# Deferring the low-half splits of the h3 tiles by one tile on the vector engine

A Trainium2 kernel in raw Bass, reviewed for correctness before it was run.

## The reference

~~~python
import jax, jax.numpy as jnp
from jax import lax
import numpy as np
D_MODEL = 1024
BATCH = 1
SEQ = 1024
DEPTH = 1
D_CONV = D_MODEL
CONV_A_WIDTH = 31
D_RNN = 1536
N_RNN_HEADS = 16
RNN_HEAD_DIM = D_RNN // N_RNN_HEADS
CONV_B_WIDTH = 4
LRU_C = 8.0
D_FF = 4 * D_MODEL
EPS = 1e-6
SPLITS = (D_CONV, D_CONV, D_RNN, D_RNN, D_MODEL, D_MODEL)
D_IN = sum(SPLITS)
def rms_norm(x, g):
    xf = x.astype(jnp.float32)
    y = xf * lax.rsqrt(jnp.mean(xf * xf, axis=-1, keepdims=True) + EPS)
    return (y * g.astype(jnp.float32)).astype(x.dtype)
def layer_norm(x, g, b):
    xf = x.astype(jnp.float32)
    mu = jnp.mean(xf, axis=-1, keepdims=True)
    xc = xf - mu
    y = xc * lax.rsqrt(jnp.mean(xc * xc, axis=-1, keepdims=True) + EPS)
    return (y * g.astype(jnp.float32) + b.astype(jnp.float32)).astype(x.dtype)
def causal_depthwise_conv(u, w, b):
    k = w.shape[0]
    y = lax.conv_general_dilated(
        u, w[:, None, :].astype(u.dtype), window_strides=(1,), padding=[(k - 1, 0)],
        dimension_numbers=("NWC", "WIO", "NWC"), feature_group_count=u.shape[-1])
    return y + b
def block_diag_linear(x, w, b):
    bsz, s, c = x.shape
    xh = x.reshape(bsz, s, N_RNN_HEADS, RNN_HEAD_DIM)
    y = jnp.einsum("bshi,hij->bshj", xh, w).reshape(bsz, s, c)
    return y + b
def rg_lru(x, w_a, b_a, w_x, b_x, lam):
    s = x.shape[1]
    r = jax.nn.sigmoid(block_diag_linear(x, w_a, b_a).astype(jnp.float32))
    i = jax.nn.sigmoid(block_diag_linear(x, w_x, b_x).astype(jnp.float32))
    log_a = -LRU_C * r * jax.nn.softplus(-lam.astype(jnp.float32))
    a = jnp.exp(log_a)
    mult = jnp.sqrt(-jnp.expm1(2.0 * log_a))
    is_start = (jnp.arange(s) == 0)[None, :, None]
    mult = jnp.where(is_start, 1.0, mult)
    bterm = mult * i * x.astype(jnp.float32)
    def combine(left, right):
        a_l, b_l = left
        a_r, b_r = right
        return a_r * a_l, a_r * b_l + b_r
    _, h = lax.associative_scan(combine, (a, bterm), axis=1)
    return h.astype(x.dtype)
def first_inputs(seed: int = 0) -> dict:
    key = jax.random.key(seed)
    ks = jax.random.split(key, 32)
    f32 = jnp.float32
    L = DEPTH
    def nrm(k, shape, scale):
        return jax.random.normal(k, shape, f32) * scale
    x = jax.random.normal(ks[0], (BATCH, SEQ, D_MODEL), f32)
    g_mix = 1.0 + nrm(ks[1], (L, D_MODEL), 0.02)
    w_in = nrm(ks[2], (L, D_MODEL, D_IN), D_MODEL ** -0.5)
    b_in = nrm(ks[3], (L, D_IN), 0.02)
    conv_a_w = nrm(ks[4], (L, CONV_A_WIDTH, D_CONV), CONV_A_WIDTH ** -0.5)
    conv_a_b = nrm(ks[5], (L, D_CONV), 0.02)
    ln_g = 1.0 + nrm(ks[6], (L, D_CONV), 0.02)
    ln_b = nrm(ks[7], (L, D_CONV), 0.02)
    w_a_out = nrm(ks[8], (L, D_CONV, D_MODEL), D_CONV ** -0.5)
    conv_b_w = nrm(ks[9], (L, CONV_B_WIDTH, D_RNN), CONV_B_WIDTH ** -0.5)
    conv_b_b = nrm(ks[10], (L, D_RNN), 0.02)
    w_rg_a = nrm(ks[11], (L, N_RNN_HEADS, RNN_HEAD_DIM, RNN_HEAD_DIM), RNN_HEAD_DIM ** -0.5)
    b_rg_a = nrm(ks[12], (L, D_RNN), 0.02)
    w_rg_x = nrm(ks[13], (L, N_RNN_HEADS, RNN_HEAD_DIM, RNN_HEAD_DIM), RNN_HEAD_DIM ** -0.5)
    b_rg_x = nrm(ks[14], (L, D_RNN), 0.02)
    a0 = jax.random.uniform(ks[15], (L, D_RNN), f32, 0.9, 0.999)
    s0 = a0 ** (1.0 / LRU_C)
    lam = jnp.log(s0) - jnp.log1p(-s0)
    w_b_out = nrm(ks[16], (L, D_RNN, D_MODEL), D_RNN ** -0.5)
    w_o = nrm(ks[17], (L, D_MODEL, D_MODEL), D_MODEL ** -0.5)
    g_mlp = 1.0 + nrm(ks[18], (L, D_MODEL), 0.02)
    w_1 = nrm(ks[19], (L, D_MODEL, D_FF), D_MODEL ** -0.5)
    w_2 = nrm(ks[20], (L, D_FF, D_MODEL), D_FF ** -0.5)
    g_final = 1.0 + nrm(ks[21], (D_MODEL,), 0.02)
    return {"x": x, "g_mix": g_mix, "w_in": w_in, "b_in": b_in,
            "conv_a_w": conv_a_w, "conv_a_b": conv_a_b, "ln_g": ln_g, "ln_b": ln_b,
            "w_a_out": w_a_out, "conv_b_w": conv_b_w, "conv_b_b": conv_b_b,
            "w_rg_a": w_rg_a, "b_rg_a": b_rg_a, "w_rg_x": w_rg_x, "b_rg_x": b_rg_x,
            "lam": lam, "w_b_out": w_b_out, "w_o": w_o, "g_mlp": g_mlp,
            "w_1": w_1, "w_2": w_2, "g_final": g_final}
def first_block(x, g_mix, w_in, b_in, conv_a_w, conv_a_b, ln_g, ln_b, w_a_out,
              conv_b_w, conv_b_b, w_rg_a, b_rg_a, w_rg_x, b_rg_x, lam, w_b_out,
              w_o, g_mlp, w_1, w_2, g_final):
    cuts = np.cumsum(SPLITS)[:-1].tolist()
    for l in range(DEPTH):
        h = rms_norm(x, g_mix[l])
        z = jnp.einsum("bsd,de->bse", h, w_in[l]) + b_in[l]
        va, ga, xb, gb, sa, sb = jnp.split(z, cuts, axis=-1)
        u = va * jax.nn.sigmoid(ga)
        u = causal_depthwise_conv(u, conv_a_w[l], conv_a_b[l])
        u = jax.nn.silu(layer_norm(u, ln_g[l], ln_b[l]))
        y_a = jnp.einsum("bsc,cd->bsd", u, w_a_out[l])
        v = causal_depthwise_conv(xb, conv_b_w[l], conv_b_b[l])
        v = rg_lru(v, w_rg_a[l], b_rg_a[l], w_rg_x[l], b_rg_x[l], lam[l])
        y_b = jnp.einsum("bsc,cd->bsd", v * jax.nn.gelu(gb), w_b_out[l])
        m = jax.nn.sigmoid(sa) * y_a + jax.nn.sigmoid(sb) * y_b
        x = x + jnp.einsum("bsd,de->bse", m, w_o[l])
        h = rms_norm(x, g_mlp[l])
        f = jnp.square(jax.nn.relu(jnp.einsum("bsd,df->bsf", h, w_1[l])))
        x = x + jnp.einsum("bsf,fd->bsd", f, w_2[l])
    return rms_norm(x, g_final)
CHUNK = 64
GROUP_W = 512
N_GROUPS = 3
D_MIX = N_GROUPS * GROUP_W
H_A = 4
DH_A = GROUP_W // H_A
CONV_K = 4
POOL_WINDOWS = (2, 4, 8, 16)
N_POOL = len(POOL_WINDOWS)
DC_B = GROUP_W // N_POOL
H_C = 4
DH_C = GROUP_W // H_C
N_MEM = 256
_SIZES = (2 * GROUP_W, GROUP_W, GROUP_W, GROUP_W, 2 * H_A, GROUP_W, GROUP_W, GROUP_W, GROUP_W)
N_IN = sum(_SIZES)
_OFFS = tuple(int(v) for v in np.cumsum(_SIZES)[:-1])
def rmsnorm(x, g):
    xf = x.astype(jnp.float32)
    y = xf * lax.rsqrt(jnp.mean(xf * xf, axis=-1, keepdims=True) + EPS)
    return (y * g.astype(jnp.float32)).astype(x.dtype)
def causal_dwconv(x, w, b):
    S = x.shape[1]
    xp = jnp.pad(x, ((0, 0), (CONV_K - 1, 0), (0, 0)))
    return b + sum(xp[:, j:j + S] * w[j] for j in range(CONV_K))
def mlstm_chunkwise(q, k, v, ig, logf):
    B, S, H, D = q.shape
    NC, L = S // CHUNK, CHUNK
    to_c = lambda a: a.reshape(B, NC, L, H, D).transpose(0, 3, 1, 2, 4)
    q, k, v = to_c(q), to_c(k), to_c(v)
    ig = ig.reshape(B, NC, L, H).transpose(0, 3, 1, 2)
    logf = logf.reshape(B, NC, L, H).transpose(0, 3, 1, 2)
    b = jnp.cumsum(logf, axis=-1)
    bL = b[..., -1]
    g = bL[..., None] - b + ig
    gmax = jnp.max(g, axis=-1)
    w = jnp.exp(g - gmax[..., None])
    kv_loc = jnp.einsum('bhcld,bhcle->bhcde', k * w[..., None], v)
    n_loc = jnp.einsum('bhcld,bhcl->bhcd', k, w)
    def step(carry, inp):
        C, n, m = carry
        kv_c, n_c, bL_c, gmax_c = inp
        m_new = jnp.maximum(bL_c + m, gmax_c)
        a = jnp.exp(bL_c + m - m_new)
        bc = jnp.exp(gmax_c - m_new)
        C_new = a[..., None, None] * C + bc[..., None, None] * kv_c
        n_new = a[..., None] * n + bc[..., None] * n_c
        return (C_new, n_new, m_new), (C, n, m)
    init = (jnp.zeros((B, H, D, D), jnp.float32), jnp.zeros((B, H, D), jnp.float32),
            jnp.zeros((B, H), jnp.float32))
    mv = lambda a: jnp.moveaxis(a, 2, 0)
    _, (C_prev, n_prev, m_prev) = lax.scan(step, init, (mv(kv_loc), mv(n_loc), mv(bL), mv(gmax)))
    C_prev = jnp.moveaxis(C_prev, 0, 2)
    n_prev = jnp.moveaxis(n_prev, 0, 2)
    m_prev = jnp.moveaxis(m_prev, 0, 2)
    causal = jnp.tril(jnp.ones((L, L), dtype=bool))
    dmat = jnp.where(causal, b[..., :, None] - b[..., None, :] + ig[..., None, :], -jnp.inf)
    inter = b + m_prev[..., None]
    m_t = jnp.maximum(inter, jnp.max(dmat, axis=-1))
    s = jnp.einsum('bhcld,bhcsd->bhcls', q, k) * jnp.exp(dmat - m_t[..., None])
    a_t = jnp.exp(inter - m_t)
    num = a_t[..., None] * jnp.einsum('bhcld,bhcde->bhcle', q, C_prev) + jnp.einsum('bhcls,bhcse->bhcle', s, v)
    den = a_t * jnp.einsum('bhcld,bhcd->bhcl', q, n_prev) + jnp.sum(s, axis=-1)
    h = num / jnp.maximum(jnp.abs(den), jnp.exp(-m_t))[..., None]
    return h.transpose(0, 2, 3, 1, 4).reshape(B, S, H, D)
def mlstm_branch(qk_raw, v, o, ig, fg, conv_w, conv_b, norm_g):
    B, S, _ = v.shape
    f32 = jnp.float32
    qk = jax.nn.silu(causal_dwconv(qk_raw, conv_w, conv_b))
    q, k = jnp.split(qk, 2, axis=-1)
    q = q.astype(f32).reshape(B, S, H_A, DH_A)
    k = k.astype(f32).reshape(B, S, H_A, DH_A) * (DH_A ** -0.5)
    vh = v.astype(f32).reshape(B, S, H_A, DH_A)
    h = mlstm_chunkwise(q, k, vh, ig.astype(f32), jax.nn.log_sigmoid(fg.astype(f32)))
    h = jax.nn.sigmoid(o.astype(f32)).reshape(B, S, H_A, DH_A) * h
    h = h * lax.rsqrt(jnp.mean(h * h, axis=-1, keepdims=True) + EPS)
    h = h * norm_g.astype(f32).reshape(H_A, DH_A)
    return h.reshape(B, S, GROUP_W).astype(v.dtype)
def pool_branch(u, w, scale):
    B, S, _ = u.shape
    uf = u.astype(jnp.float32).reshape(B, S, N_POOL, DC_B)
    cs = jnp.cumsum(uf, axis=1)
    t1 = jnp.arange(1, S + 1, dtype=jnp.float32)
    pooled = []
    for gi, win in enumerate(POOL_WINDOWS):
        c = cs[:, :, gi]
        lo = jnp.pad(c, ((0, 0), (win, 0), (0, 0)))[:, :S]
        cnt = jnp.minimum(t1, float(win))[None, :, None]
        pooled.append((c - lo) / cnt)
    p = (jnp.stack(pooled, axis=2) - uf).astype(u.dtype)
    y = jnp.einsum('bsgc,gcd->bsgd', p, w).reshape(B, S, GROUP_W)
    return y * scale
def mem_attn_branch(qc, mem, mem_norm_g, w_kv):
    B, S, _ = qc.shape
    mn = rmsnorm(mem, mem_norm_g)
    kv = mn @ w_kv
    km, vm = jnp.split(kv, 2, axis=-1)
    km = km.reshape(B, N_MEM, H_C, DH_C)
    vm = vm.reshape(B, N_MEM, H_C, DH_C)
    q = qc.reshape(B, S, H_C, DH_C)
    s = jnp.einsum('bshd,bmhd->bhsm', q, km).astype(jnp.float32) * (DH_C ** -0.5)
    p = jax.nn.softmax(s, axis=-1).astype(vm.dtype)
    return jnp.einsum('bhsm,bmhd->bshd', p, vm).reshape(B, S, GROUP_W)
def second_inputs(seed: int = 0) -> dict:
    key = jax.random.key(seed)
    ks = jax.random.split(key, 16)
    nrm = jax.random.normal
    f32 = jnp.float32
    x = nrm(ks[0], (BATCH, SEQ, D_MODEL), f32)
    mem = nrm(ks[1], (BATCH, N_MEM, D_MODEL), f32)
    norm_g = 1.0 + 0.1 * nrm(ks[2], (DEPTH, D_MODEL), f32)
    w_in = nrm(ks[3], (DEPTH, D_MODEL, N_IN), f32) * D_MODEL ** -0.5
    b_i = 0.1 * nrm(ks[4], (DEPTH, H_A), f32)
    b_f = jnp.linspace(3.0, 6.0, H_A, dtype=f32)[None, :] + 0.1 * nrm(ks[5], (DEPTH, H_A), f32)
    b_gates = jnp.concatenate([b_i, b_f], axis=-1)
    conv_w = nrm(ks[6], (DEPTH, CONV_K, 2 * GROUP_W), f32) * CONV_K ** -0.5
    conv_b = 0.02 * nrm(ks[7], (DEPTH, 2 * GROUP_W), f32)
    mlstm_norm_g = 1.0 + 0.1 * nrm(ks[8], (DEPTH, GROUP_W), f32)
    pool_w = nrm(ks[9], (DEPTH, N_POOL, DC_B, DC_B), f32) * DC_B ** -0.5
    pool_scale = 1.0 + 0.1 * nrm(ks[10], (DEPTH, GROUP_W), f32)
    mem_norm_g = 1.0 + 0.1 * nrm(ks[11], (DEPTH, D_MODEL), f32)
    w_mem_kv = nrm(ks[12], (DEPTH, D_MODEL, 2 * GROUP_W), f32) * D_MODEL ** -0.5
    w_out = nrm(ks[13], (DEPTH, D_MIX, D_MODEL), f32) * D_MIX ** -0.5
    final_norm_g = 1.0 + 0.1 * nrm(ks[14], (D_MODEL,), f32)
    return {"x": x, "mem": mem, "norm_g": norm_g, "w_in": w_in, "b_gates": b_gates,
            "conv_w": conv_w, "conv_b": conv_b, "mlstm_norm_g": mlstm_norm_g,
            "pool_w": pool_w, "pool_scale": pool_scale, "mem_norm_g": mem_norm_g,
            "w_mem_kv": w_mem_kv, "w_out": w_out, "final_norm_g": final_norm_g}
def second_block(x, mem, norm_g, w_in, b_gates, conv_w, conv_b, mlstm_norm_g, pool_w, pool_scale,
              mem_norm_g, w_mem_kv, w_out, final_norm_g):
    for l in range(DEPTH):
        h = rmsnorm(x, norm_g[l])
        proj = h @ w_in[l]
        qk_raw, v, o, z_a, gates, u, z_b, qc, z_c = jnp.split(proj, _OFFS, axis=-1)
        gates = gates + b_gates[l]
        ig, fg = gates[..., :H_A], gates[..., H_A:]
        y_a = mlstm_branch(qk_raw, v, o, ig, fg, conv_w[l], conv_b[l], mlstm_norm_g[l]) * jax.nn.silu(z_a)
        y_b = pool_branch(u, pool_w[l], pool_scale[l]) * jax.nn.silu(z_b)
        y_c = mem_attn_branch(qc, mem, mem_norm_g[l], w_mem_kv[l]) * jax.nn.silu(z_c)
        x = x + jnp.concatenate([y_a, y_b, y_c], axis=-1) @ w_out[l]
    return rmsnorm(x, final_norm_g)
def setup_inputs(seed=0):
    out = dict(first_inputs(seed))
    for name, value in second_inputs(seed + 1).items():
        if name != "x":
            out[name + "_2"] = value
    return out
def reference(
    x, g_mix, w_in, b_in, conv_a_w, conv_a_b, ln_g, ln_b, w_a_out, conv_b_w, conv_b_b, w_rg_a,
    b_rg_a, w_rg_x, b_rg_x, lam, w_b_out, w_o, g_mlp, w_1, w_2, g_final, mem_2, norm_g_2,
    w_in_2, b_gates_2, conv_w_2, conv_b_2, mlstm_norm_g_2, pool_w_2, pool_scale_2, mem_norm_g_2,
    w_mem_kv_2, w_out_2, final_norm_g_2,
):
    x = first_block(
        x, g_mix, w_in, b_in, conv_a_w, conv_a_b, ln_g, ln_b, w_a_out, conv_b_w, conv_b_b,
        w_rg_a, b_rg_a, w_rg_x, b_rg_x, lam, w_b_out, w_o, g_mlp, w_1, w_2, g_final,
    )
    return second_block(
        x, mem_2, norm_g_2, w_in_2, b_gates_2, conv_w_2, conv_b_2, mlstm_norm_g_2, pool_w_2,
        pool_scale_2, mem_norm_g_2, w_mem_kv_2, w_out_2, final_norm_g_2,
    )
_drawn_inputs = setup_inputs
def setup_inputs(seed=0):
    import zlib
    import numpy as np
    out = dict(_drawn_inputs(seed))
    spreads = {}
    factors = {'g_mix': 4.681,
     'conv_a_b': 3.622,
     'ln_g': 16.255,
     'ln_b': 26.858,
     'b_rg_a': 8.0,
     'b_rg_x': 8.0,
     'g_mlp': 3.041,
     'conv_b_2': 40.015,
     'mem_norm_g_2': 8.0,
     'mlstm_norm_g_2': 4.378,
     'pool_scale_2': 4.824}
    for name, (base, spread) in spreads.items():
        noise = np.random.default_rng([zlib.crc32(name.encode()), seed]).standard_normal(out[name].shape)
        drawn = base * np.exp(spread * noise) if base else spread * noise
        out[name] = __import__('jax').numpy.asarray(drawn.astype(out[name].dtype))
    for name, factor in factors.items():
        out[name] = (out[name] * factor).astype(out[name].dtype)
    return out
~~~

## The kernel before

This version passed the check below.

Parts that the change does not touch are left out, as marked.

~~~python
import concourse.bass as bass
from concourse import mybir
from contextlib import ExitStack
F32 = mybir.dt.float32
F32R = mybir.dt.float32r
ALU = mybir.AluOpType
ACT = mybir.ActivationFunctionType
P = 128
HALF = 512
KB = 1024
SEQ = 1024
D = 1024
D_RNN = 1536
HEADS, HEAD = 16, 96
TAPS_A, TAPS_B = 31, 4
D_FF = 4096
EPS = 1e-6
LRU_C = 8.0
GROUP = 512
HD = 128
NH = GROUP // HD
TAPS_C = 4
N_MEM = 256
WINDOWS = (2, 4, 8, 16)
NT = SEQ // P
DT = D // P
BIG = 3.0e38
Z_VA, Z_GA, Z_XB, Z_GB, Z_SA, Z_SB = 0, D, 2 * D, 2 * D + D_RNN, 2 * D + 2 * D_RNN, 3 * D + 2 * D_RNN
Y_QK, Y_V, Y_O, Y_ZA = 0, 2 * GROUP, 3 * GROUP, 4 * GROUP
Y_G = 5 * GROUP
Y_U = Y_G + 2 * NH
Y_ZB, Y_QC, Y_ZC = Y_U + GROUP, Y_U + 2 * GROUP, Y_U + 3 * GROUP
PARAMS = [("g_mix", 8), ("b_in", 56), ("conv_a_b", 8), ("ln_g", 8), ("ln_b", 8), ("conv_b_b", 12),
# ... lines 34 to 36 left out
ROWS = sum(n for _, n in PARAMS)
assert ROWS == 4 * P
NG, GT = D_RNN // (3 * P), 3
NR = D_RNN // P
PAIRS = [(0, 0), (1, 0), (0, 1), (1, 1), (2, 1), (1, 2), (2, 2)]
FC = D_FF // D
NM = N_MEM // P
NP, PAIR = NT // 2, 2 * P
PAD_A, PAD_B, PAD_C, PAD_U = TAPS_A - 1, TAPS_B - 1, TAPS_C - 1, 16
SCALE = float(HD) ** -0.5
# ... lines 47 to 85 left out
def build_program(nc, A, out):
    ctx = ExitStack()
    with ctx:
# ... lines 89 to 126 left out
        C = lambda name, j: par[:, offsets[name] + j:offsets[name] + j + 1]
        CH = lambda name, j: parh[:, offsets[name] + j:offsets[name] + j + 1]
        banks = [ctx.enter_context(nc.psum_tensor(f"bank{i}", [P, HALF], F32)) for i in range(8)]
# ... lines 130 to 137 left out
        def need(key, src, row0, kt, col0, cols):
            piece = src[row0:row0 + kt * P, col0:col0 + cols].rearrange("(k p) c -> p k c", p=P)
            number[key] = len(blocks)
            blocks.append(([((0, cols), piece)], kt, cols))
        def need_rnn(kind, col, g, t):
            need((kind, g, t), w_in, 0, DT, col + (g * GT + t) * P, P)
# ... lines 144 to 146 left out
        EARLY, STAGED = 2, 5
        MIX = [("ya", 0), ("ya", 1), ("ya", 2), ("sa", 5), ("ya", 3), ("sa", 6), ("ya", 4), ("sa", 7), ("ya", 5), ("ya", 6), ("ya", 7)]
        FIRST = [("xb", 0, 0), ("gb", 0, 0), ("gb", 0, 1)]
# ... lines 150 to 176 left out
        KV_AT = {5: (0, 1), 6: tuple(range(2, 2 * NH))}
# ... lines 178 to 191 left out
        number["gates"] = number["gates",] = len(blocks)
        blocks.append(([((0, NH), gate_cols(Y_G)), ((32, 32 + NH), gate_cols(Y_G + NH))], DT, P))
        for g in range(NH + 1):
            if g < NH:
# ... lines 196 to 231 left out
        for name, rows in PARAMS:
# ... lines 233 to 236 left out
            while done < rows:
                r = offsets[name] + done
                n = min(rows - done, P - r % P)
                row_pieces[r // P].append((rows_in[r // P][r % P:r % P + n, :], flat_rows[done:done + n, :]))
                done += n
        h = pair("h", "h", 0, DT)
# ... lines 243 to 248 left out
        G = [sb(f"gelu{t}", "g", o + 4096 * t, [P, SEQ]) for t in range(GT)]; o += 4096 * GT
# ... lines 250 to 260 left out
        KEPT = DT - 2
        acc = [sb(f"acc{n}", "g", o + 4096 * n, [P, SEQ]) for n in range(2)]; o += 2 * 4096
        u_in = [sb(f"u_in{n}", "g", o + 4224 * n, [P, PAD_A + SEQ + 2]) for n in range(2)]
        uc_dram = nc.dram_tensor("uc_dram", (KEPT, P, SEQ), F32).ap()
# ... lines 265 to 270 left out
        mx = pair("mx", "h", 0, DT)
        x1 = [sb(f"x1_{j}", "y", 4096 * j, [P, SEQ]) for j in range(DT)]
        xcols = [sb(f"xcols{n}", "g", 64 * KB + 2048 * n, [P, NT // 2, P]) for n in range(2)]
        squares = [sb(f"squares{n}", "g", 68 * KB + 2048 * n, [P, HALF]) for n in range(2)]
# ... lines 275 to 277 left out
        ff = pair("ff", "h", 0, DT)
        GG, GF2 = small[:, 64:72], gcol[:, :].rearrange("p (j n) -> p j n", n=2)
        g_final, norm_g = (par[:, offsets[n]:offsets[n] + DT] for n in ("g_final", "norm_g_2"))
        mem_in = sb("mem_in", "g", 24 * KB, [P, NM, D])
# ... lines 282 to 287 left out
        y1_row = sb("y1_row", "g", 53 * KB, [P, SEQ])
        tmp2 = [sb(f"tmp_2_{n}", "g", 73 * KB + 2048 * n, [P, HALF]) for n in range(4)]
        h3 = pair("h3", "h", 0, DT)
        y1 = x1
        row = [sb(f"row{n}", "g", (57 + 4 * n if n < 4 else 81) * KB, [P, SEQ]) for n in range(5)]
        R = lambda n: row[n][0:NH, :]
# ... lines 294 to 296 left out
        rows_dram = nc.dram_tensor("rows_dram", (2, NH, SEQ), F32).ap()
        mp_dram = nc.dram_tensor("mp_dram", (NH, NT), F32).ap()
        sz_dram = nc.dram_tensor("sz_dram", (NH, P, SEQ), F32).ap()
# ... lines 300 to 337 left out
        SA_AT_SQUARE, SA_AT_SILU = [11, 15], [(0, 0), (0, 4), (0, 8)]
# ... lines 339 to 344 left out
        points = Points({n: ctx.enter_context(nc.semaphore(n)) for n in signals}
                        | {f"{n}_landed": ctx.enter_context(nc.semaphore(f"{n}_landed")) for n in landings})
# ... lines 347 to 468 left out
        def tensor(pe):
# ... lines 470 to 674 left out
            w.wait_ge(*at("r12", 0))
            spread(8, 0, "h3_scale")
            def tiles_together(keys, half, right, right_name, middle=None):
                together = [bank(*key, half) for key in keys]
                for n in range(DT):
# ... lines 680 to 687 left out
                    if middle and n == 4:
                        middle()
            tiles_together([("gates",), ("u", 0)], 0, h3, "h3", lambda: stat_sums(1))
            ring.names, ring.turn = ring.names + [("x1_var", 0), ("stat", 1)], 6
            block_product(number["u", 1], ("u", 1, 0), h3, "h3", 0, used=False)
            w.wait_ge(*at("r12", 1))
            spread(8, 1, "h3_scale")
            for half in range(2):
                spread(0, half, "y1_scale")
            tiles_together([("gates",), ("u", 0), ("u", 1)], 1, h3, "h3")
            def pool_product(g):
                k = number["pw", g]
# ... lines 700 to 706 left out
            for g in range(NH):
                block(("zb", g), h3, "h3")
                pool_product(g)
                if g + 2 < NH:
                    block(("u", g + 2), h3, "h3")
            b = bank("x_turn")
            w.wait_ge(*at("x_row"))
# ... lines 714 to 718 left out
            for g in range(NH):
                block(("qc", g), h3, "h3")
                for tp in range(NT // 2):
                    b = bank("scores", g, tp)
# ... lines 723 to 727 left out
                    last.then_inc(*up("pe_done", ("scores", g, tp)))
                block(("zc", g), h3, "h3")
                for tp in range(NT // 2):
                    b = bank("pt", g, tp)
# ... lines 732 to 745 left out
            for j in range(2 * NH):
                block(("qk", j), h3, "h3")
            for g in range(NH):
                block(("v", g), h3, "h3")
                w.wait_ge(*at("v_copy", g, 1))
                for half in range(2):
# ... lines 752 to 755 left out
            for g in range(NH):
                block(("o", g), h3, "h3")
            for g in range(NH):
                block(("za", g), h3, "h3")
            stat_user = ring.names[7]
            ring.names, ring.turn = ring.names[:7], 0
# ... lines 762 to 838 left out
        def scalar(act):
# ... lines 840 to 1044 left out
            for j in range(DT):
                ahead(number["wo", j] + 2)
                for half in range(2):
                    w.wait_ge(*at("x1_sum", j, half))
                    w.wait_ge(*at("mx_lo", j, 0))
                    act.activation(x1[j][:, cut(half)], bank("wo", j, half)[:], ACT.Copy).then_inc(
                        *did(("x1", j, half), ("free", "wo", j, half)))
                    w.wait_ge(*now("act_done"))
                    w.wait_ge(*at("ya", DT - 1, 1))
                    split_hi(("h2_hi", j, half), h2[0][j][:, cut(half)], x1[j][:, cut(half)], C("g_mlp", j))
                    if j:
                        w.wait_ge(*(at("square_total", j - 1, half) if j > 1 else at("mixed", DT - 1, 1)))
                        act.activation(squares[half][:], x1[j][:, cut(half)], ACT.Square).then_inc(*did(("squares", j, half)))
                    else:
                        w.wait_ge(*at("var", half))
                        act.activation(sum_banks[half][:], x1[j][:, cut(half)], ACT.Square).then_inc(*did(("squares", j, half)))
            def stat_square(j, half):
                at_sq = 2 * j + half
                w.wait_ge(*at("x2", j, half))
                w.wait_ge(*(at("square_sums", (at_sq - 4) // 2, half) if at_sq >= 4 else at("w1", FC - 1, DT - 1, 1)))
                act.activation(sqm[at_sq % 4][:], x1[j][:, cut(half)], ACT.Square).then_inc(*did(("sqm", j, half)))
            def memory_tile(m):
                w.wait_ge(*at("mem_turned", m // 2 * 2))
# ... lines 1068 to 1117 left out
            def h3_part(half, *tiles):
                for j in tiles:
                    n = (half * DT + j) % 4
                    w.wait_ge(*at("h3_z", j, half))
                    w.wait_ge(*at("w2", FC - 1, DT - 1, 1))
                    split_hi(("h3_hi", j, half), h3[0][j][:, cut(half)], tmp2[n][:])
            columns = lambda n, half: slice(8 * n + 4 * half, 8 * n + 4 * half + 4)
            for j in (DT - 2, DT - 1):
# ... lines 1126 to 1154 left out
            def zb_tile(g):
                for half in range(2):
# ... lines 1157 to 1159 left out
                    else:
                        w.wait_ge(*at("h3_lo", 4 + half, 1))
                    act.activation(tmp2[half][:], bank("zb", g, half)[:], ACT.Tanh, scale=0.5).then_inc(*did(("zb_tanh", g, half)))
            def split_yp(g):
                for half in range(2):
                    w.wait_ge(*at("yp_product", g, half))
                    w.wait_ge(*at("pw", g, 1))
                    split_hi(("yp_hi", g, half), yp[0][g][:, cut(half)], tmp2[2 + half][:])
            gate_rows(0)
            u_tile(0, 0)
# ... lines 1170 to 1201 left out
            for g in range(NH):
# ... lines 1203 to 1219 left out
                for half in range(2):
                    w.wait_ge(*at("zc", g, half))
                    w.wait_ge(*(at("zc_gate", g - 1, half) if g else at("yp_product", NH - 1, 1)))
                    act.activation(tmp2[half][:], bank("zc", g, half)[:], ACT.Tanh, scale=0.5).then_inc(*did(("zc_tanh", g, half)))
                for tp in range(NT // 2):
                    w.wait_ge(*at("pt_turned", g, tp))
# ... lines 1226 to 1229 left out
                for half in range(2):
                    w.wait_ge(*at("yc_product", g, half))
                    w.wait_ge(*at("ob", 3, 1, 1))
                    split_hi(("yc_hi", g, half), yc[0][g][:, cut(half)], tmp2[2 + half][:])
            for c4 in range(4):
                ahead(number["oc", c4] + 2)
# ... lines 1236 to 1363 left out
        def vector(dve):
# ... lines 1365 to 1379 left out
            def bank(*name):
                return banks[place[name]]
            def split_lo(name, lo, value, hi, *more):
                dve.tensor_tensor(lo, value, hi.bitcast(F32), ALU.subtract).then_inc(*did(name, *more))
            def scaled_lo(name, lo, value, scale, hi, *more):
# ... lines 1385 to 1447 left out
            def gate_tile(g, c):
# ... lines 1449 to 1466 left out
                w.wait_ge(*at(f"vg{g}_hi", c))
                split_lo((f"vg{g}_lo", c, 0), vg[1][c][:], T1[:], vg[0][c][:], (f"vg{g}_lo", c, 1))
            tap = [0, 0]
            started = [0]
# ... lines 1471 to 1601 left out
            for half in range(2):
                w.wait_ge(*at("ln_root", half))
                dve.reciprocal(sum_banks[half][:], sum_banks[half][:]).then_inc(*did())
                own()
                for j in range(DT):
                    dve.scalar_tensor_tensor(uc[j][:, cut(half)], uc[j][:, cut(half)], C("ln_g", j), sum_banks[half][:], ALU.mult,
                                             ALU.mult).then_inc(*did(("z", j, half)))
                for j in range(DT + 1):
                    if j < DT:
                        w.wait_ge(*at("z_half", j, half))
                        dve.scalar_tensor_tensor(uc[j][:, cut(half)], mean_banks[j % 2][:], 1.0, uc[j][:, cut(half)], ALU.add,
                                                 ALU.mult).then_inc(*did(("silu", j, half),
                                                                         *([("free", "lnt", j % 2)] if half and j >= DT - 2 else [])))
                    if j:
                        w.wait_ge(*at("un_hi", j - 1, half))
                        split_lo(("un_lo", j - 1, half), un[1][j - 1][:, cut(half)], uc[j - 1][:, cut(half)],
                                 un[0][j - 1][:, cut(half)])
                    if (half, j) in SA_AT_SILU:
                        ahead(number["sa", 2 + SA_AT_SILU.index((half, j))] + 3)
            def mix(j, half):
                b = bank("ya", j, half)
                w.wait_ge(*at("ya", j, half))
                w.wait_ge(*at("sa_tanh", j, half))
                dve.scalar_tensor_tensor(sa[j][:, cut(half)], sa[j][:, cut(half)], 1.0, b[:], ALU.add, ALU.mult).then_inc(
                    *did(("free", "ya", j, half)))
                own()
                dve.tensor_tensor(yb[j][:, cut(half)], yb[j][:, cut(half)], sa[j][:, cut(half)], ALU.add).then_inc(
                    *did(("mixed", j, half)))
            def split_mix(j):
                w.wait_ge(*at("mx_hi", j))
                scaled_lo(("mx_lo", j, 0), mx[1][j][:], yb[j][:], 0.5, mx[0][j][:], ("mx_lo", j, 1))
            for half in range(2):
                for j in range(3):
                    mix(j, half)
                    if half:
                        ahead(number["ya", j] + 3)
            for kind, j in MIX[3:]:
                ahead(number[kind, j] + 2)
                if kind == "ya":
                    for half in range(2):
                        mix(j, half)
                elif j == DT - 1:
                    for i in range(5):
                        split_mix(i)
                if kind == "ya" and j >= 5:
                    split_mix(j)
            for j in range(DT):
                ahead(number["wo", j] + 2)
                for half in range(2):
                    w.wait_ge(*at("h2_hi", j, half))
                    scaled_lo(("h2_lo", j, half), h2[1][j][:, cut(half)], x1[j][:, cut(half)], C("g_mlp", j), h2[0][j][:, cut(half)])
                    if j:
                        total = sum_banks[half] if j < DT - 1 else squares[half]
                        w.wait_ge(*at("squares", j, half))
                        dve.tensor_tensor(total[:], sum_banks[half][:], squares[half][:], ALU.add).then_inc(*did(("square_total", j, half)))
            dve.memset(gcol[:], 1.0).then_inc(*did())
            own()
            dve.tensor_tensor(GF2[:, :, 1], g_final, g_final, ALU.mult).then_inc(*did(("gf2",)))
            dve.tensor_tensor(GG, g_final, norm_g, ALU.mult).then_inc(*did(("gg",)))
            def square_sums(j, half):
                total, weighted, sq_ = square_sum[0][:, cut(half)], square_sum[1][:, cut(half)], sqm[(2 * j + half) % 4]
                w.wait_ge(*at("sqm", j, half))
                own()
                if j:
                    dve.tensor_tensor(total, total, sq_[:], ALU.add).then_inc(*did())
                    dve.scalar_tensor_tensor(weighted, sq_[:], GF2[:, j, 1:2], weighted, ALU.mult, ALU.add).then_inc(
                        *did(("square_sums", j, half)))
                else:
                    dve.tensor_copy(total, sq_[:]).then_inc(*did())
                    dve.tensor_scalar(weighted, sq_[:], GF2[:, j, 1:2], None, ALU.mult).then_inc(*did(("square_sums", j, half)))
            def x2_tile(f, j, half):
                b = bank("w2", f, j, half)
                w.wait_ge(*at("w2", f, j, half))
                if f:
                    w.wait_ge(*at("x1_add", f - 1, j, half))
                dve.tensor_tensor(x1[j][:, cut(half)], x1[j][:, cut(half)], b[:], ALU.add).then_inc(
                    *did(("x1_add", f, j, half), ("free", "w2", f, j, half), *([("x2", j, half)] if f == FC - 1 else [])))
            def memory_tile(m):
                w.wait_ge(*at("mn_hi", m))
                scaled_lo(("mn_lo", m), mn[1][m][:], bank("mem", m // 2 * 2)[:, m % 2 * N_MEM:(m % 2 + 1) * N_MEM],
                          C("mem_norm_g_2", m), mn[0][m][:], *([("free", "mem", m - 1)] if m % 2 else []))
            for f in range(FC):
                for j in range(DT):
                    ahead(number["w1", f, j] + 2)
                    if (f, j) == (0, 0):
                        for half in range(2):
                            w.wait_ge(*at("square_sum", half))
                            dve.tensor_scalar(factor[:, cut(half)], sum_banks[half][:], 1.0 / D, EPS, ALU.mult, ALU.add).then_inc(
                                *did(("x1_var", half), ("free", "x1_var", half)))
                            w.wait_ge(*at("factor_root", half))
                            dve.reciprocal(factor[:, cut(half)], factor[:, cut(half)]).then_inc(*did(("factor", half)))
                        own()
                    for half in range(2):
                        t, b = tmp[half], bank("w1", f, j, half)
                        w.wait_ge(*at("w1", f, j, half))
                        if f or j:
                            w.wait_ge(*(at(f"ff{f}_lo", j - 1, half) if j else at(f"ff{f - 1}_lo", DT - 1, half)))
                        dve.scalar_tensor_tensor(t[:], b[:], 0.0, factor[:, cut(half)], ALU.max, ALU.mult).then_inc(
                            *did(("relu", f, j, half), ("free", "w1", f, j, half)))
                        w.wait_ge(*at("ff_hi", f, j, half))
                        split_lo((f"ff{f}_lo", j, half), ff[1][j][:, cut(half)], t[:], ff[0][j][:, cut(half)])
                if f < FC - 1:
                    for j in range(DT):
                        ahead(number["w2", f, j] + 2)
                        for half in range(2):
                            x2_tile(f, j, half)
            for j in range(DT - 2):
                ahead(number["w2", FC - 1, j] + 2)
                for half in range(2):
                    x2_tile(FC - 1, j, half)
                if j:
                    for half in range(2):
                        square_sums(j - 1, half)
                if j == 1:
                    for t in range(NM):
                        w.wait_ge(*at("mem_square", t))
                        mean(slice(16 + t, 17 + t), f"mem{t}")
                    for t in range(NM):
                        inverse(slice(16 + t, 17 + t), f"mem{t}")
                        own()
                        dve.tensor_scalar(mem_in[:, t, :], mem_in[:, t, :], stat[:, 16 + t:17 + t], None, ALU.mult).then_inc(
                            *did(("mem_normed", t)))
                if j in (3, 4):
                    for m in range(4 * j - 12, 4 * j - 8):
                        memory_tile(m)
            for half in range(2):
                square_sums(DT - 3, half)
            for c in range(2, 2 * NH):
                ahead(number["kv", c] + 2)
            columns = lambda n, half: slice(8 * n + 4 * half, 8 * n + 4 * half + 4)
            def means(half):
                w.wait_ge(*at("stat", half))
                both_ = stat[:, 0:2 * NT].rearrange("p (n t) -> p n t", n=2)[:, :, 4 * half:4 * half + 4]
                dve.tensor_copy(both_, stat_bank[:, 0:2 * NT].rearrange("p (n t) -> p n t", n=2)[:, :, 4 * half:4 * half + 4]).then_inc(
                    *did(("free", "stat", half)))
                own()
                mean(columns(0, half), f"r1_{half}")
            def second_means(half):
                r1, r2, square = stat[:, columns(0, half)], stat[:, columns(1, half)], small[:, 72 + 4 * half:76 + 4 * half]
                inverse(columns(0, half), f"r1_{half}")
                own()
                dve.tensor_tensor(square, r1, r1, ALU.mult).then_inc(*did())
                own()
                dve.tensor_tensor(r2, r2, square, ALU.mult).then_inc(*did())
                own()
                mean(columns(1, half), f"r2_{half}")
            def factors(half):
                r1, r2 = stat[:, columns(0, half)], stat[:, columns(1, half)]
                inverse(columns(1, half), f"r2_{half}")
                own()
                dve.tensor_tensor(r2, r2, r1, ALU.mult).then_inc(*did(("r12", half)))
            def h3_part(half, *tiles):
                b = bank("h3_scale", half)
                for j in tiles:
                    n = (half * DT + j) % 4
                    w.wait_ge(*at("h3_scale", half))
                    if half or j >= 4:
                        w.wait_ge(*(at("h3_lo", j - 4, half) if j >= 4 else at("h3_lo", j + 4, 0)))
                    dve.scalar_tensor_tensor(tmp2[n][:], x1[j][:, cut(half)], GG[:, j:j + 1], b[:], ALU.mult, ALU.mult).then_inc(
                        *did(("h3_z", j, half), *([("free", "h3_scale", half)] if j == DT - 1 else [])))
                    w.wait_ge(*at("h3_hi", j, half))
                    split_lo(("h3_lo", j, half), h3[1][j][:, cut(half)], tmp2[n][:], h3[0][j][:, cut(half)])
            for j in (DT - 2, DT - 1):
                x2_tile(FC - 1, j, 0)
                square_sums(j, 0)
            means(0)
            second_means(0)
            factors(0)
            w.wait_ge(*at("kv", 2 * NH - 1))
            for n in range(3):
                dve.memset(uw[n][:, 0:PAD_U], 0.0).then_inc(*did(*([("u_clear",)] if n == 2 else [])))
            x2_tile(FC - 1, DT - 2, 1)
            ahead(number["w2", FC - 1, DT - 2] + 3)
            square_sums(DT - 2, 1)
            x2_tile(FC - 1, DT - 1, 1)
            square_sums(DT - 1, 1)
            ahead(number["w2", FC - 1, DT - 1] + 3)
            h3_part(0, 0, 1, 2, 3, 4)
            means(1)
            h3_part(0, 5)
            second_means(1)
            h3_part(0, 6)
            factors(1)
            h3_part(0, 7)
            h3_part(1, *range(DT))
            def y1_start(half, first):
                w.wait_ge(*at("y1_row", half))
                for j in range(first, first + 4):
                    dve.scalar_tensor_tensor(y1[j][:, cut(half)], x1[j][:, cut(half)], C("g_final", j), y1_row[:, cut(half)], ALU.mult,
                                             ALU.mult).then_inc(*did(("y1_start", j, half)))
            def gate_sums():
                w.wait_ge(*at("f_row"))
                dve.scalar_tensor_tensor(R(3), R(2), -1.0, R(2), ALU.mult, ALU.min).then_inc(*did(("f_min",)))
                w.wait_ge(*at("f_ln"))
                dve.scalar_tensor_tensor(R(2), R(2), 0.0, R(3), ALU.min, ALU.subtract).then_inc(*did())
                dve.memset(R(4), 1.0).then_inc(*did())
                own()
                dve.memset(chunks(4)[:, :, 0:1], 0.0).then_inc(*did())
                own()
                dve.tensor_tensor_scan(R(3), R(4), R(2), 0.0, ALU.mult, ALU.add).then_inc(*did())
                own()
                dve.tensor_tensor(R(0), R(0), R(3), ALU.subtract).then_inc(*did(("x_row",)))
            def gate_maxima():
                dve.memset(R(4), BIG).then_inc(*did())
                own()
                dve.memset(chunks(4)[:, :, 0:1], -BIG).then_inc(*did())
                own()
                dve.tensor_tensor_scan(R(2), R(4), R(0), -BIG, ALU.min, ALU.max).then_inc(*did())
                own()
                dve.tensor_tensor_scan(mm4, chunks(2)[:, :, P - 1], chunks(3)[:, :, P - 1], 0.0, ALU.max, ALU.add).then_inc(*did())
                dve.memset(mp4, 0.0).then_inc(*did())
                own()
                dve.tensor_copy(mp4[:, 1:NT], mm4[:, 0:NT - 1]).then_inc(*did())
                own()
                dve.tensor_tensor(chunks(1), chunks(2), mp4.unsqueeze(2).broadcast_to([NH, NT, P]), ALU.max).then_inc(*did(("m_row",)))
                own()
                dve.scalar_tensor_tensor(R(4), R(3), -1.0, R(1), ALU.mult, ALU.subtract).then_inc(*did(("nb_row",)))
            def silu2(to, scratch, b, points_):
                dve.scalar_tensor_tensor(to, scratch, 1.0, b, ALU.add, ALU.mult).then_inc(*did(*points_))
            def add_blocks(key, before):
                for c4 in range(4):
                    ahead(number[key, c4] + 2)
                    for c in range(2):
                        for half in range(2):
                            j, b = c4 * 2 + c, bank(key, c4, c, half)
                            w.wait_ge(*at(key, c4, c, half))
                            w.wait_ge(*at(before, j, half))
                            dve.tensor_tensor(y1[j][:, cut(half)], y1[j][:, cut(half)], b[:], ALU.add).then_inc(
                                *did(("free", key, c4, c, half), (f"y1_{key}", j, half), *([("y1", j, half)] if key == "oc" else [])))
            def pooled(g):
                window = WINDOWS[g]
                src, step, first = 0, 1, 1
                w.wait_ge(*at("u_copy", g, 1))
                own()
                while step < window:
                    dst = 1 if src != 1 else 2
                    dve.tensor_tensor(uw[dst][:, first:], uw[src][:, first:], uw[src][:, first - step:PAD_U + SEQ - step],
                                      ALU.add).then_inc(*did())
                    own()
                    src, step = dst, step * 2
                    first += step
                w.wait_ge(*at("rcnt"))
                dve.tensor_tensor(uw[src][:, PAD_U:PAD_U + window], uw[src][:, PAD_U:PAD_U + window],
                                  rcnt[:, 16 * g:16 * g + window], ALU.mult).then_inc(*did())
                own()
                dve.scalar_tensor_tensor(uw[src][:, PAD_U:], uw[src][:, PAD_U:], 1.0 / window, uw[0][:, PAD_U:], ALU.mult,
                                         ALU.subtract).then_inc(*did(("pooled", g)))
                w.wait_ge(*at("pooled_hi", g))
                split_lo(("pooled_lo", g), yp[1][g][:], uw[src][:, PAD_U:], yp[0][g][:])
            def zb_tile(g):
                for half in range(2):
                    w.wait_ge(*at("zb_tanh", g, half))
                    if g:
                        w.wait_ge(*at("yp_product", g - 1, 1))
                    silu2(zb[:, cut(half)], tmp2[half][:], bank("zb", g, half)[:], [("zb_gate", g, half), ("free", "zb", g, half)])
            def yp_tile(g):
                for half in range(2):
                    t, b = tmp2[2 + half], bank("pw", g, half)
                    w.wait_ge(*at("pw", g, half))
                    w.wait_ge(*at("zb_gate", g, half))
                    if g:
                        w.wait_ge(*at("yp_lo", g - 1, half))
                    dve.scalar_tensor_tensor(t[:], b[:], CH("pool_scale_2", g), zb[:, cut(half)], ALU.mult, ALU.mult).then_inc(
                        *did(("yp_product", g, half), ("free", "pw", g, half)))
                    w.wait_ge(*at("yp_hi", g, half))
                    split_lo(("yp_lo", g, half), yp[1][g][:, cut(half)], t[:], yp[0][g][:, cut(half)])
            ahead(number["gates"] + 3)
            ahead(number["u", 0] + 3)
            pooled(0)
            for g in range(NH):
                ahead(number["zb", g] + 2)
                zb_tile(g)
                if g + 1 < NH:
                    pooled(g + 1)
                ahead(number["pw", g] + 2)
                yp_tile(g)
                if g + 2 < NH:
                    ahead(number["u", g + 2] + 2)
                if g == 0:
                    gate_sums()
                if g < 2:
                    for first in (0, 4):
                        y1_start(g, first)
                if g == 2:
                    gate_maxima()
            w.wait_ge(*at("x_turned"))
            dve.tensor_copy(xcol[:], bank("x_turn")[:, 0:NH * NT]).then_inc(*did(("xcol",), ("free", "x_turn")))
            add_blocks("ob", "y1_start")
            for g in range(NH):
                ahead(number["qc", g] + 2)
                for tp in range(NT // 2):
                    scores = bank("scores", g, tp)[:].rearrange("p (q m) -> p q m", q=2)
                    top, total = small[:, 100 + 4 * tp:102 + 4 * tp], small[:, 102 + 4 * tp:104 + 4 * tp]
                    w.wait_ge(*at("scores", g, tp))
                    if g:
                        w.wait_ge(*at("pt_turned", g - 1, tp))
                    dve.tensor_reduce(top, scores, mybir.AxisListType.X, ALU.max).then_inc(*did())
                    own()
                    dve.tensor_scalar(top, top, -SCALE, None, ALU.mult).then_inc(*did(("top", g, tp)))
                    w.wait_ge(*at("exp", g, tp, 1))
                    dve.reciprocal(total, total).then_inc(*did())
                    own()
                    for q in range(2):
                        dve.tensor_scalar(pr[tp][:, q, :], pr[tp][:, q, :], total[:, q:q + 1], None, ALU.mult).then_inc(
                            *did(*([("pr", g, tp)] if q else [])))
                ahead(number["zc", g] + 2)
                for half in range(2):
                    w.wait_ge(*at("zc_tanh", g, half))
                    if g:
                        w.wait_ge(*at("yc_product", g - 1, 1))
                    silu2(zc[:, cut(half)], tmp2[half][:], bank("zc", g, half)[:], [("zc_gate", g, half), ("free", "zc", g, half)])
                for half in range(2):
                    t, b = tmp2[2 + half], bank("read_out", g, half)
                    w.wait_ge(*at("read_out", g, half))
                    w.wait_ge(*at("zc_gate", g, half))
                    w.wait_ge(*(at("yc_lo", g - 1, half) if g else at("yp_lo", NH - 1, half)))
                    dve.scalar_tensor_tensor(t[:], b[:], 0.5, zc[:, cut(half)], ALU.mult, ALU.mult).then_inc(
                        *did(("yc_product", g, half), ("free", "read_out", g, half)))
                    w.wait_ge(*at("yc_hi", g, half))
                    split_lo(("yc_lo", g, half), yc[1][g][:, cut(half)], t[:], yc[0][g][:, cut(half)])
            add_blocks("oc", "y1_ob")
            w.wait_ge(*at("oc", 3, 1, 1))
            dve.memset(work[0][:, 0:PAD_C], 0.0).then_inc(*did())
            dve.memset(work[1][:, 0:PAD_C], 0.0).then_inc(*did(("qk_pad",)))
            for j in range(2 * NH):
                to = (q_all if j < NH else k_all)[:, j % NH, :]
                ahead(number["qk", j] + 2)
                w.wait_ge(*at("qk_copy", j, 1))
                for m in range(TAPS_C):
                    weight, source = CH("conv_w_2", m * 2 * NH + j), work[0][:, m:m + SEQ]
                    if m == 0:
                        dve.tensor_scalar(to, source, weight, CH("conv_b_2", j), ALU.mult, ALU.add).then_inc(*did())
                    else:
                        own()
                        dve.scalar_tensor_tensor(to, source, weight, to, ALU.mult, ALU.add).then_inc(
                            *did(*([("qk_conv", j)] if m == TAPS_C - 1 else [])))
# ... lines 1938 to 2031 left out
            def gate_heads(tiles):
# ... lines 2033 to 2042 left out
                w.wait_ge(*at("ya_hi", tiles[-1]))
                split_lo(("ya_lo", tiles[0]), ya_lo[:, :, tok], ov, ya_hi[:, p, :, own_], *([("ya_lo", tiles[1])] if tiles[1:] else []))
            front(0)
            for c in range(NT):
# ... lines 2047 to 2049 left out
                if c == 0:
                    w.wait_ge(*at("last_hi"))
                    split_lo(("last_lo",), last_lo[:], last_raw[:], last_hi[:])
                if c % 2 == 1:
                    last = c == NT - 1
# ... lines 2055 to 2082 left out
def kernel(**inputs):
# ... lines 2084 to 2095 left out
    for name, a in [*inputs.items(), *constants.items()]:
        a = np.ascontiguousarray(a)
        arrays[f"in_{name}"] = a
        A[name] = nc.dram_tensor(f"in_{name}", a.shape, mybir.dt.from_np(a.dtype), kind="ExternalInput").ap()
    out = nc.dram_tensor("out_0", (1, SEQ, D), F32, kind="ExternalOutput").ap()
# ... lines 2101 to 2104 left out
~~~

## The change

Each h3 tile is scaled on the vector engine, rounded to its high part on the scalar engine, and subtracted on the vector engine to give the low part. The earlier code waited for the scalar engine's high part directly after each scaling. The new code keeps one scaled tile pending and issues the next tile's scaling before the pending subtraction, so the scalar engine's rounding overlaps vector work. Explicit `h3_low()` calls drain the pending tile at the end of each half.

~~~diff
--- before.py
+++ after.py
@@ -1749,19 +1749,24 @@
                 r1, r2 = stat[:, columns(0, half)], stat[:, columns(1, half)]
                 inverse(columns(1, half), f"r2_{half}")
                 own()
                 dve.tensor_tensor(r2, r2, r1, ALU.mult).then_inc(*did(("r12", half)))
+            scaled = []
+            def h3_low():
+                j, half = scaled.pop()
+                w.wait_ge(*at("h3_hi", j, half))
+                split_lo(("h3_lo", j, half), h3[1][j][:, cut(half)], tmp2[(half * DT + j) % 4][:], h3[0][j][:, cut(half)])
             def h3_part(half, *tiles):
                 b = bank("h3_scale", half)
                 for j in tiles:
-                    n = (half * DT + j) % 4
                     w.wait_ge(*at("h3_scale", half))
                     if half or j >= 4:
                         w.wait_ge(*(at("h3_lo", j - 4, half) if j >= 4 else at("h3_lo", j + 4, 0)))
-                    dve.scalar_tensor_tensor(tmp2[n][:], x1[j][:, cut(half)], GG[:, j:j + 1], b[:], ALU.mult, ALU.mult).then_inc(
-                        *did(("h3_z", j, half), *([("free", "h3_scale", half)] if j == DT - 1 else [])))
-                    w.wait_ge(*at("h3_hi", j, half))
-                    split_lo(("h3_lo", j, half), h3[1][j][:, cut(half)], tmp2[n][:], h3[0][j][:, cut(half)])
+                    dve.scalar_tensor_tensor(tmp2[(half * DT + j) % 4][:], x1[j][:, cut(half)], GG[:, j:j + 1], b[:], ALU.mult,
+                                             ALU.mult).then_inc(*did(("h3_z", j, half), *([("free", "h3_scale", half)] if j == DT - 1 else [])))
+                    if scaled:
+                        h3_low()
+                    scaled.append((j, half))
             for j in (DT - 2, DT - 1):
                 x2_tile(FC - 1, j, 0)
                 square_sums(j, 0)
             means(0)
@@ -1782,9 +1787,11 @@
             second_means(1)
             h3_part(0, 6)
             factors(1)
             h3_part(0, 7)
+            h3_low()
             h3_part(1, *range(DT))
+            h3_low()
             def y1_start(half, first):
                 w.wait_ge(*at("y1_row", half))
                 for j in range(first, first + 4):
                     dve.scalar_tensor_tensor(y1[j][:, cut(half)], x1[j][:, cut(half)], C("g_final", j), y1_row[:, cut(half)], ALU.mult,
~~~

## The check

The check is the build for the chip, then a run in the instruction-level simulator with its race detector on. The run must end, and the outputs must be finite and agree with the reference within bounds. The ways it can end:

A. it passes
B. a data race: two accesses to the same memory (SBUF, PSUM or DRAM) that nothing orders, a PSUM bank conflict among them
C. a semaphore race: a wait that different increments can meet, or an increment or clear that is not ordered with a wait and can change what the wait sees
D. deadlock or hang: instructions wait on each other for ever, whether the build finds the cycle, the simulator stops, or the run times out
E. NaN or inf turns up in an output or on the way
F. wrong values: finite, but they differ from the reference by more than the check allows
G. a read of memory that was never written or still holds another tile's data, or an access out of bounds
H. the build refuses the kernel: no space, an operand or instruction that the hardware rules do not allow, or a check of the builder such as low-precision accumulation
I. the chip stops the program with an error

## The review, before the run

**New vector order.** Write z for the scaling and lo for the low split.
- `h3_part(0, 0, 1, 2, 3, 4)` now issues z0, z1, lo0, z2, lo1, z3, lo2, z4, lo3. It leaves (4, 0) in `scaled`.
- `means(1)` follows.
- `h3_part(0, 5)` issues z5, then lo4.
- `second_means(1)` follows, then z6, lo5, then `factors(1)`, then z7, lo6. The explicit drain issues lo7.
- Half 1 follows the same pattern and is drained by the last `h3_low()`.

**tmp2 reuse.** The slot is `(half * DT + j) % 4`. z4 overwrites slot 0 and waits for `h3_lo` 0, which is already issued; z5 waits for lo1, and so on. In half 1, tiles 0 to 3 wait for `at("h3_lo", j + 4, 0)`. Those are lo4 to lo7, and all are issued by the drain. The scalar engine's read of a slot is covered because each lo waits for `h3_hi`. Safe.

**Pending list.** It never holds more than one entry when `pop()` runs, and it is empty after each drain. Every (j, half) gets exactly one z and one lo. Tile indices and operands match the old code. Safe.

**h3_scale bank.** Its free point stays on z7 of each half, the last read of the bank. Safe.

**Second scale spread.** The tensor engine finishes the half-0 products, which need lo7, before `w.wait_ge(*at("r12", 1))` and the spread for half 1. The vector engine issues lo7 before its first half-1 scaling waits for `h3_scale` 1. The explicit drain covers this dependency.

**Scalar root steps.** `second_means(1)` needs the root of r1_1. z5 and the mean are both issued before it, so either scalar order of hi5 and that root can proceed. The same holds for z6 and r2_1.

**The stat handshake, the least trusted place.** `means(1)` begins with `w.wait_ge(*at("stat", half))`. The tensor engine produces that point in `stat_sums(1)`, which it reaches through `tiles_together([("gates",), ("u", 0)], 0, h3, "h3", lambda: stat_sums(1))`. The callback runs at the end of the body of `for n in range(DT)`, under `if middle and n == 4: middle()`.

The products of tiles 0 to 4 therefore come first. The loop body is not shown. Its right operand is the hi/lo pair `h3`, so iteration 4 should read `h3[1][4]` and wait for `h3_lo` (4, 0).

In the old code lo4 was the last vector instruction before `means(1)`, which matches `n == 4` exactly. In the new code lo4 is issued only inside `h3_part(0, 5)`, after `means(1)`. The cycle is:
- The vector engine sits in `means(1)`, waiting for `stat` 1.
- The tensor engine sits in iteration n = 4, waiting for `h3_lo` (4, 0), with `stat_sums(1)` behind it.
- lo4 stands behind `means(1)` on the vector engine.

The Trainium skill's PSUM page says the vector queue is strict FIFO and that matmuls start and complete in program order, so neither side can overtake. The scalar engine cannot help. It can finish hi4, but its next work needs either z5 or the mean of r1_1, and both are behind the blocked wait.

The cycle disappears only if the hidden body delays the low product of tile 4 past the callback. Nothing visible suggests that.

**Numerics, bounds and initialisation.** The arithmetic and shapes are unchanged, so there is no new source of NaN, wrong values or unwritten reads. No instruction form is new, so a refused build is unlikely.

**Chances:** A 9%, B 2%, C 1%, D 85%, E 0.5%, F 1%, G 0.5%, H 0.5%, I 0.5%.

Forecast: D.

## The result

The version deadlocked.

~~~text
DeadlockException: Deadlock detected!
simulate(): machine quiescent with 57 timeline(s) still parked — deadlock:
  core 0 I-14053: parked on SemWait { wait: SyncWait { sync_type: semaphore, id: 102, ant_name: Some("dve_done"), wait_mode: sem_ge_imm, wait_value: Some(987), wait_reg: None }, receive_overhead_ns: 8 }
  core 0 I-14055: parked on DeviceAcquire { device: Engine { engine: Activation, component: WAIT_STAGE }, role: OTHER, parts: DeviceParts { mask: 65535, mode: 0 } }
  core 0 I-14057: parked on DeviceAcquire { device: Engine { engine: Activation, component: WAIT_STAGE }, role: OTHER, parts: DeviceParts { mask: 65535, mode: 0 } }
  core 0 I-14059: parked on DeviceAcquire { device: Engine { engine: Activation, component: WAIT_STAGE }, role: OTHER, parts: DeviceParts { mask: 65535, mode: 0 } }
  core 0 I-14061: parked on DeviceAcquire { device: Engine { engine: Activation, component: WAIT_STAGE }, role: OTHER, parts: DeviceParts { mask: 65535, mode: 0 } }
  core 0 I-14063: parked on DeviceAcquire { device: Engine { engine: Activation, component: WAIT_STAGE }, role: OTHER, parts: DeviceParts { mask: 65535, mode: 0 } }
  core 0 I-17168: parked on SemWait { wait: SyncWait { sync_type: semaphore, id: 100, ant_name: Some("pe_done"), wait_mode: sem_ge_imm, wait_value: Some(470), wait_reg: None }, receive_overhead_ns: 7 }
  core 0 I-17170: parked on DeviceAcquire { device: Engine { engine: DVE, component: WAIT_STAGE }, role: OTHER, parts: DeviceParts { mask: 65535, mode: 0 } }
  core 0 I-17171: parked on DeviceAcquire { device: Engine { engine: DVE, component: WAIT_STAGE }, role: OTHER, parts: DeviceParts { mask: 65535, mode: 0 } }
  core 0 I-17173: parked on DeviceAcquire { device: Engine { engine: DVE, component: WAIT_STAGE }, role: OTHER, parts: DeviceParts { mask: 65535, mode: 0 } }
  core 0 I-17175: parked on DeviceAcquire { device: Engine { engine: DVE, component: WAIT_STAGE }, role: OTHER, parts: DeviceParts { mask: 65535, mode: 0 } }
  core 0 I-17177: parked on DeviceAcquire { device: Engine { engine: DVE, component: WAIT_STAGE }, role: OTHER, parts: DeviceParts { mask: 65535, mode: 0 } }
  core 0 I-17179: parked on DeviceAcquire { device: Engine { engine: DVE, component: WAIT_STAGE }, role: OTHER, parts: DeviceParts { mask: 65535, mode: 0 } }
  core 0 I-17181: parked on DeviceAcquire { device: Engine { engine: DVE, component: WAIT_STAGE }, role: OTHER, parts: DeviceParts { mask: 65535, mode: 0 } }
  core 0 I-17182: parked on DeviceAcquire { device: Engine { engine: DVE, component: WAIT_STAGE }, role: OTHER, parts: DeviceParts { mask: 65535, mode: 0 } }
[cut]
~~~

## The repair

A later version passed the same check. Against the failing version:

~~~diff
--- before.py
+++ after.py
@@ -679,19 +679,19 @@
                 for n in range(DT):
                     w.wait_ge(*at(f"{right_name}_lo", n, half))
                     for key, b in zip(keys, together):
                         k = number[key]
                         hi, lo = weight_views(k)
                         w.wait_ge(*at("w", k))
                         point = [(*key, half)] + ([("used", k)] if half else []) if n == DT - 1 else None
                         three_products(b[:], (hi[:, n, :], lo[:, n, :]), (right[0][n][:, cut(half)], right[1][n][:, cut(half)]), n == 0,
                                        point)
-                    if middle and n == 4:
+                    if middle and n == 3:
                         middle()
             tiles_together([("gates",), ("u", 0)], 0, h3, "h3", lambda: stat_sums(1))
             ring.names, ring.turn = ring.names + [("x1_var", 0), ("stat", 1)], 6
             block_product(number["u", 1], ("u", 1, 0), h3, "h3", 0, used=False)
             w.wait_ge(*at("r12", 1))
             spread(8, 1, "h3_scale")
             for half in range(2):
                 spread(0, half, "y1_scale")
             tiles_together([("gates",), ("u", 0), ("u", 1)], 1, h3, "h3")
~~~

## Why

**The fault.** The change moves the low split of tile 4 behind a wait whose release depends on that split.

**Vector order.** In `h3_part`, each trip now issues the tile's scaling, then the previous tile's low split through `if scaled: h3_low()`, then `scaled.append((j, half))`.
- The call `h3_part(0, 0, 1, 2, 3, 4)` issues the scalings of tiles 0 to 4 but the low splits of tiles 0 to 3 only. It returns with (4, 0) in `scaled`.
- The next call is `means(1)`, which opens with `w.wait_ge(*at("stat", half))`.
- The low split of tile 4 is issued only after that, in `h3_part(0, 5)`, behind the scaling of tile 5.

In the earlier code the low split of tile 4 was the last vector instruction before `means(1)`.

**Tensor order.** The repair's context shows the loop body of `tiles_together`. Each trip begins with `w.wait_ge(*at(f"{right_name}_lo", n, half))`, then issues the products, then runs `if middle and n == 4:` and `middle()`. For the call with `lambda: stat_sums(1)`, the half is 0 and the right operand is `h3`. So `stat_sums(1)` stands behind the wait for `h3_lo` (4, 0).

**The cycle, in code order.**
- The vector engine has `means(1)` first and the low split of tile 4 later. It waits at `means(1)` for the sums.
- The tensor engine has the wait for `h3_lo` (4, 0) first and `stat_sums(1)` later. It waits for the low split.

Each engine holds what the other needs, later in its own in-order stream.

The scalar engine cannot break the cycle. Rounding tile 4 makes the split ready, but the split has not been reached on the vector engine. The next scalar steps should need the scaling of tile 5 or the mean of `r1_1`, though part of that scalar code is left out; both come after the blocked vector wait.

**The message.** The two `SemWait` lines name no engine; their engines are inferred from the ids and the lines that follow each. The front parked vector instruction, I-17168, waits for `pe_done` at 470, and the DVE lines printed after it stand in `WAIT_STAGE`. The front Activation instruction, I-14053, waits for `dve_done` at 987. This is vector waiting for tensor and scalar waiting for vector, as the cycle predicts. The tensor engine's own line does not appear before the output is cut.

**The repair.** Its one changed line is `if middle and n == 3:`. The callback now runs after the trip that waits for `h3_lo` (3, 0). The vector engine issues that split before `means(1)`, inside `h3_part(0, 0, 1, 2, 3, 4)`. The sums can then be made, `means(1)` returns, tile 5 is scaled and the low split of tile 4 follows. The tensor engine's wait on trip n = 4 is met.

This removes the cycle itself and keeps the deferred splits. Every other line of the repair's diff is unchanged context. The second `tiles_together` call passes no `middle`, so the line does not affect it.

Calling `h3_low()` before `means(1)` should also break the cycle, and would require the later `if scaled` test to find the list empty, which it allows. That is not run, and it gives up the overlap at that point.

**Not settled.** The counts 470 and 987 cannot be tied to named points, because the code that assigns them is left out. Whether the scalar engine stood at tile 5 or at the root step is also not shown.

## On a chip

The fault would hang a chip too, since each wait can be met only by an instruction queued behind the other wait; this is not run on a chip. It rests on the code order and on the Trainium skill's PSUM page, which says the vector queue is strict FIFO and that matmuls start and complete in program order, and its hang guide lists unsatisfiable semaphore waits as a cause of hangs.

## The review in hindsight

The review was right in letter and in cause. The deciding step was "In the new code lo4 is issued only inside `h3_part(0, 5)`, after `means(1)`", set against the callback condition `n == 4` on the tensor engine. Listing the new vector order in full, with (4, 0) left in `scaled`, is what exposed it.

The review had to infer that trip 4 waits for `h3_lo` (4, 0), because the loop body was left out, and it said so. The repair's context confirms it: the wait is the first line of the trip, so the callback could not run before it. No real flaw shows in the steps that led to the forecast.

## What to carry to other kernels

When a software pipeline defers the second half of a step by one trip, list what is still pending at every point where the loop is split by other work. For each wait in that other work, follow the producing engine back through its own program order and check that it does not need the pending item first. An index in another engine's code, such as the trip after which a callback runs, may encode the old order and has to be checked against the new one. A drain at the end of the whole loop does not cover a wait placed in its middle.
